# A change to a kernel

A Trainium2 kernel in raw Bass. Each change is traced through the code before it is run; then its result is given, and at the end why.

## The inputs

From the reference program:

~~~python
D_MODEL = 1024
BATCH = 1
SEQ = 256
DEPTH = 2
CHUNK = 64
EPS = 1e-6
HEAD_DIM = 64
ATTN_WIDTH = D_MODEL // 2
ATTN_HEADS = ATTN_WIDTH // HEAD_DIM
ROPE_DIM = HEAD_DIM // 4
ROPE_THETA = 500000.0
IDX_HEADS = 4
IDX_DIM = 64
IDX_SCALE = (IDX_DIM ** -0.5) * (IDX_HEADS ** -0.5)
TOPK_MAX = 256
QBLOCK = 64
CONV_WIDTH = D_MODEL // 2
CONV_GROUPS = 8
CONV_K = 3
N_BRANCH = 2
MLP_HIDDEN = 4 * D_MODEL
PROJ_SIZES = (ATTN_WIDTH, ATTN_WIDTH, ATTN_WIDTH, IDX_HEADS * IDX_DIM, IDX_DIM, IDX_HEADS,
              CONV_WIDTH, CONV_WIDTH, CONV_WIDTH, N_BRANCH * D_MODEL)
IN_COLS = sum(PROJ_SIZES)
DEPTH_2 = 1
N_HEADS_A = 8
N_KV_A = 2
GROUP_A = N_HEADS_A // N_KV_A
N_HEADS_B = 8
WINDOW = 128
WIN_BLOCK = 128
T5_BUCKETS = 32
T5_MAX_DIST = 128
GRID_W = 64
NA_ROWS = 8
NA_COLS = 16
PEER_HEADS = 8
PEER_KEYS = 128
N_EXPERTS = PEER_KEYS * PEER_KEYS
PEER_QDIM = 256
PEER_HALF = PEER_QDIM // 2
PEER_TOPK = 16
PEER_CHUNK = 128
NEG = -1e30
W_QA = N_HEADS_A * HEAD_DIM
def setup_inputs(seed=0):
    out = dict(first_inputs(seed))
    for name, value in second_inputs(seed + 1).items():
        if name != "x":
            out[name + "_2"] = value
    return out
def setup_inputs(seed=0):
    import zlib
    import numpy as np
    out = dict(_drawn_inputs(seed))
    spreads = {}
    factors = {'norm1_g_2': 4.387,
     'sink_a_2': 64.0,
     'out_norm_a_2': 58.667,
     'out_norm_b_2': 51.328,
     'final_g_2': 23.235,
     'norm2_g_2': 13.419}
    for name, (base, spread) in spreads.items():
        noise = np.random.default_rng([zlib.crc32(name.encode()), seed]).standard_normal(out[name].shape)
        drawn = base * np.exp(spread * noise) if base else spread * noise
        out[name] = __import__('jax').numpy.asarray(drawn.astype(out[name].dtype))
    for name, factor in factors.items():
        out[name] = (out[name] * factor).astype(out[name].dtype)
    return out
~~~

## The kernel

This version passes the check below. Parts that the changes do not touch are left out, as marked.

~~~python
import numpy as np
from contextlib import ExitStack
import concourse.bass as bass
from concourse import mybir
F32 = mybir.dt.float32
F32R = mybir.dt.float32r
U32 = mybir.dt.uint32
ALU = mybir.AluOpType
ACT = mybir.ActivationFunctionType
AX = mybir.AxisListType
ENG = mybir.EngineType
P = 128
T, D = 256, 1024
NT, KD = T // P, D // P
LAYERS = 2
H, DH = 8, 64
W = H * DH
KW = W // P
IH = 4
TOPK = T // 4
CHUNK = 64
TAPS = 3
HID = 4 * D
KH = HID // P
ROPE, ROPE_THETA = DH // 4, 500000.0
EPS = 1e-6
WINDOW, T5_BUCKETS, T5_MAX = 128, 32, 128
GRID_W, NA_ROWS, NA_COLS = 64, 8, 16
ROWS = T // GRID_W
PH, PK, PT = 8, 128, 16
BIAS_W = T + P
T5_W = BIAS_W + P
NA_DR = 2 * ROWS - 1
ROOT_GUESS = float(0x5F3759DF)
BIG = 1e30
OUT_OF_BLOCK = -3.0e38
TAKEN = -3.4e38
PIECE = 1024
RING = 4
AHEAD = 3
N_LAYER = 60 + 2 * KH
N_ADA = 6 * KD
N_MIXER2 = 18 + KD
N_QUERY = 2 * PH
N_PIECES = LAYERS * N_LAYER + N_ADA + N_MIXER2 + N_QUERY + 2 * PK
SEL_PIECES = 8
FIRST = PH * SEL_PIECES + RING
assert N_LAYER % RING == 0 and N_ADA % RING == 0
class Line:
    def __init__(self, eng, sem):
        self.eng, self.sem, self.n, self.seen = eng, sem, 0, {}
    def wait(self, *marks):
        for mark in marks:
            if mark is None:
                continue
            sem, value = mark
            if isinstance(value, int):
                if self.seen.get(sem.name, 0) >= value:
                    continue
                self.seen[sem.name] = value
            self.eng.wait_ge(sem, value)
    def done(self, instruction):
        instruction.then_inc(self.sem, 1)
        self.n += 1
        return self.sem, self.n
    def go(self, marks, method, *args, **kw):
        self.wait(*marks)
        return self.done(method(*args, **kw))
    def restart(self):
        self.n, self.seen = 0, {}
def build(nc, stream, x_in, gains1, gains2, conv_w, b_ada, c_cols, kept_in, rope_in, na_mask_in,
          t5_in, t5_hot, rpb_pad, sinks, sub_keys, gain_out, out):
    ctx = ExitStack()
    with ctx:
        def sb(c, name, shape, dt=F32):
            return c.enter_context(nc.sbuf_tensor(name, shape, dt))
        def sem(name):
            return ctx.enter_context(nc.semaphore(name))
        t5_dram = nc.dram_tensor("t5_by_distance", [1, H * T5_W], F32, kind="Internal").ap()
        t5_rows = nc.dram_tensor("t5_rows", [P, H * T5_W], F32, kind="Internal").ap()
        rpb_rows = nc.dram_tensor("rpb_rows", [GRID_W, H * NA_DR * P], F32, kind="Internal").ap()
        x_dram = nc.dram_tensor("x_parked", [NT, P, D], F32, kind="Internal").ap()
        gate_dram = nc.dram_tensor("gate2_parked", [1, D], F32, kind="Internal").ap()
        raw = sb(ctx, "raw", [P, RING, PIECE])
        w_hi = sb(ctx, "w_hi", [P, RING, PIECE], F32R)
        w_lo = sb(ctx, "w_lo", [P, RING, PIECE], F32R)
        u_hi = sb(ctx, "u_hi", [P, KD, T], F32R)
        u_lo = sb(ctx, "u_lo", [P, KD, T], F32R)
        a_hi = sb(ctx, "a_hi", [P, 2, T], F32R)
        a_lo = sb(ctx, "a_lo", [P, 2, T], F32R)
        kept = sb(ctx, "kept", [P, 2 * P + PT])
        ident, iota, iota16 = kept[:, 0:P], kept[:, P:2 * P], kept[:, 2 * P:2 * P + PT]
        st = sb(ctx, "st", [P, 10, NT])
        c_col, c_tmp = sb(ctx, "c_col", [P, KD]), sb(ctx, "c_tmp", [P, 2, KD])
        c_hi, c_lo = sb(ctx, "c_hi", [P, KD], F32R), sb(ctx, "c_lo", [P, KD], F32R)
        c_col = c_col[:, :]
        bank = [ctx.enter_context(nc.psum_tensor(f"bank{i}", [P, 512], F32)) for i in range(8)]
        landed = [sem(f"landed{i}") for i in range(RING)]
        s_hi = sem("s_hi")
        s_split = sem("s_split")
        s_used = sem("s_used")
        s_relu = sem("s_relu")
        s_act = sem("s_act")
        s_kept, s_gain0, s_gain, s_cw, s_rope, s_c = (sem(n) for n in (
            "s_kept", "s_gain0", "s_gain", "s_cw", "s_rope", "s_c"))
        s_t5, s_t5w, s_t5b, s_na, s_gain2, s_bada, s_sink, s_naw, s_sk = (sem(n) for n in (
            "s_t5", "s_t5w", "s_t5b", "s_na", "s_gain2", "s_bada", "s_sink", "s_naw", "s_sk"))
        s_x = [sem(f"s_x{i}") for i in range(2 * NT)]
        s_t5c = sem("s_t5c")
        s_park, s_back, s_out = sem("s_park"), sem("s_back"), sem("s_out")
        s_d = sem("s_d")
        s_z, s_chain, s_ha, s_hb, s_g, s_m, s_ah, s_al = (sem(n) for n in (
            "s_z", "s_chain", "s_ha", "s_hb", "s_g", "s_m", "s_ah", "s_al"))
        PE = Line(nc.tensor, sem("s_pe"))
        AC = Line(nc.scalar, sem("s_ac"))
        VE = Line(nc.vector, sem("s_ve"))
        lines = (PE, AC, VE)
        compute = bass.OrderedEngineSet([ENG.PE, ENG.Activation, ENG.DVE])
        V, S, M, G = nc.vector, nc.scalar, nc.tensor, nc.gpsimd
        at = {"piece": 0, "quads": 0}
        def dyn(k):
            return at["quads"] * k
        def split(c):
            s = c % RING
            nc.scalar.wait_ge(landed[s], dyn(16) + 16 * (c // RING + 1))
            if c >= RING:
                nc.scalar.wait_ge(s_used, dyn(RING) + (c - RING + 1))
            nc.scalar.activation(w_hi[:, s, :], raw[:, s, :], ACT.Copy).then_inc(s_hi, 1)
            nc.vector.wait_ge(s_hi, dyn(RING) + (c + 1))
            nc.vector.tensor_tensor(w_lo[:, s, :], raw[:, s, :], w_hi[:, s, :].bitcast(F32),
                                    ALU.subtract).then_inc(s_split, 1)
        def next_piece(last=False):
            c = at["piece"]
            at["piece"] = c + 1
            if not last:
                split(c + AHEAD)
            nc.tensor.wait_ge(s_split, dyn(RING) + (c + 1))
            return c % RING
        def used(instruction):
            instruction.then_inc(s_used, 1)
            return s_used, dyn(RING) + at["piece"]
        def mm3(o, lh, ll, rh, rl, start, stop):
            M.matmul(o, lh, rh, start=start, stop=False, skip_group_check=True)
            M.matmul(o, lh, rl, start=False, stop=False, skip_group_check=True)
            return M.matmul(o, ll, rh, start=False, stop=stop, skip_group_check=True)
        def piece_b(o, rhs_hi, rhs_lo, kt=KD, parts=1, last=False):
            s = next_piece(last)
            for part in range(parts):
                for k in range(kt):
                    col = (part * kt + k) * P
                    i = mm3(o[part], w_hi[:, s, col:col + P], w_lo[:, s, col:col + P],
                            rhs_hi[:, k, :], rhs_lo[:, k, :], k == 0, k == kt - 1)
            return used(i)
        def piece_a(o, lhs, ks, width, first, final):
            s = next_piece()
            for j, k in enumerate(ks):
                for tt in range(NT):
                    lh, ll = (u[:, k, tt * P:(tt + 1) * P] for u in lhs)
                    for n in range(width // 512):
                        col = j * width + n * 512
                        i = mm3(o[tt][n], lh, ll, w_hi[:, s, col:col + 512],
                                w_lo[:, s, col:col + 512], first and j == 0,
                                final and j == len(ks) - 1)
            return used(i)
        def run(steps):
            for _ in steps:
                pass
        ss_marks, norm_late, scales = [], [], []
        free = {}
        def take(i):
            PE.wait(*free.get(i, ()))
        def restart_lines():
            nc.multi_engine_barrier(compute)
            for line in lines:
                line.eng.sem_clear(line.sem)
                line.restart()
            nc.multi_engine_barrier(compute)
            free.clear()
            scales[:] = [None]
        def transposes(b, sources, marks):
            take(b)
            PE.wait(*marks)
            for j, src in enumerate(sources):
                i = M.transpose(bank[b][:, j * P:(j + 1) * P], src, ident)
            return PE.done(i)
        def split_bank(src, hi, lo, mark, extra=()):
            m = AC.go((mark, *extra), S.activation, hi, src, ACT.Copy)
            return VE.go((m, mark), V.tensor_tensor, lo, src, hi.bitcast(F32), ALU.subtract), m
        def inverse_root(ss, width, n):
            v, minus_half, y, t = (ss[:, j, 0:n] for j in (1, 2, 3, 4))
            m = VE.go(ss_marks, V.tensor_scalar, v, ss[:, 0, 0:n], 1.0 / width, EPS, ALU.mult, ALU.add)
            m1 = VE.go((m,), V.tensor_scalar, y.bitcast(U32), v.bitcast(U32), -0.5, ROOT_GUESS,
                       ALU.mult, ALU.add)
            m = VE.go((m,), V.tensor_scalar, minus_half, v, -0.5, None, ALU.mult)
            VE.wait(m1)
            for _ in range(3):
                m = VE.go((m,), V.tensor_tensor, t, y, y, ALU.mult)
                m = VE.go((m,), V.tensor_tensor, t, t, minus_half, ALU.mult)
                m = VE.go((m,), V.scalar_tensor_tensor, y, t, 1.5, y, ALU.add, ALU.mult)
            return m
        def row_scales(x, junk, marks):
            for tt in range(NT):
                for n in range(2):
                    cols = slice(n * 512, (n + 1) * 512)
                    m = AC.go((marks[tt][n],), S.activation, junk[:, tt, cols], x[:, tt, cols],
                              ACT.Square, accum_out=st[:, 5 + n, tt:tt + 1])
                yield
            m = VE.go((m,), V.tensor_tensor, st[:, 0, :], st[:, 5, :], st[:, 6, :], ALU.add)
            ss_marks[:] = [m]
            scales[:] = [inverse_root(st, D, NT)]
            yield
        def norm_to_u(x, xn, gain, marks, shift=None):
            yield from row_scales(x, xn, marks)
            yield from scaled_to_u(x, xn, gain, shift)
        def scaled_to_u(x, xn, gain, shift=None):
            r = scales[0]
            for tt in range(NT):
                for g in range(KD // 4):
                    cols = slice(g * 512, (g + 1) * 512)
                    m = VE.go((r,), V.scalar_tensor_tensor, xn[:, tt, cols], x[:, tt, cols],
                              st[:, 3, tt:tt + 1], gain[:, cols], ALU.mult, ALU.mult)
                    if shift is not None:
                        m = VE.go((m,), V.tensor_tensor, xn[:, tt, cols], xn[:, tt, cols],
                                  shift[:, cols], ALU.add)
                    b = (6, 7, 0, 1)[2 * tt + g]
                    t = transposes(b, [xn[:, tt, k * P:(k + 1) * P] for k in range(4 * g, 4 * g + 4)],
                                   (m,))
                    rows = slice(tt * P, (tt + 1) * P)
                    m1 = AC.go((t,), S.activation, u_hi[:, 4 * g:4 * g + 4, rows],
                               bank[b][:, :].rearrange("p (k n) -> p k n", k=4), ACT.Copy)
                    pending = (b, g, rows, m1, t)
# ... lines 232 to 235 left out
            while norm_late:
                m2 = lower(*norm_late.pop(0))
            PE.wait(m1, m2)
        def lower(b, g, rows, m1, t):
            dst = u_lo[:, 4 * g:4 * g + 4, rows]
            m = VE.go((m1, t), V.tensor_tensor, dst, bank[b][:, :].rearrange("p (k n) -> p k n", k=4),
                      u_hi[:, 4 * g:4 * g + 4, rows].bitcast(F32), ALU.subtract)
            free[b] = (m1, m)
            return m
        def add_to_x(x, mark):
            out_marks = [[None, None], [None, None]]
            for tt in range(NT):
                for n in range(2):
                    b = 2 * tt + n
                    cols = x[:, tt, n * 512:(n + 1) * 512]
                    m = VE.go((mark,), V.tensor_tensor, cols, cols, bank[b][:, :], ALU.add)
                    free[b] = (m,)
                    out_marks[tt][n] = m
            return out_marks
        def acc_banks():
            for b in range(4):
                take(b)
            return [[bank[0][:, :], bank[1][:, :]], [bank[2][:, :], bank[3][:, :]]]
        SAME_GROUP = [slice(h, h + 2) for h in range(0, H, 2)]
        SAME_PARITY = [slice(h, h + 3, 2) for h in (0, 1, 4, 5)]
        def attention(tt, nk, q, k, v, bias, bias_mark, buf, o, marks, pairs, sink=None):
            p, pt = buf["p"], buf["pt"]
            mx, nm, sm, ri, es = (buf["rows"][:, j, :] for j in range(5))
            for hp in range(H // 2):
                sbank = buf["score_banks"][hp]
                take(sbank)
                PE.wait(*marks)
                for e, h in enumerate(range(H)[pairs[hp]]):
                    i = M.matmul(bank[sbank][:, e * nk:(e + 1) * nk], q(h), k(h), start=True, stop=True,
                                 skip_group_check=True)
                m = PE.done(i)
                m = VE.go((m, *bias_mark, buf.get("p_free")), V.scalar_tensor_tensor,
                          p[:, pairs[hp], 0:nk],
# ... lines 274 to 286 left out
            if sink is not None:
                e_m = AC.go((m,), S.activation, es, es, ACT.Exp)
            for h in range(H):
                m1 = AC.go((m,), S.activation, p[:, h, 0:nk], p[:, h, 0:nk], ACT.Exp,
                           bias=nm[:, h:h + 1], accum_out=sm[:, h:h + 1])
                if h % 3 == 2:
# ... lines 293 to 300 left out
            for kt in range(nk // P):
                for g in range(2):
# ... lines 303 to 309 left out
                    else:
                        e1 = AC.go((t, buf.get("pt_free")), S.activation, dst, src, ACT.Copy)
                    free[b] = (e1,)
                    PE_marks = buf.setdefault("pt_marks", {})
# ... lines 314 to 316 left out
            buf["p_free"] = t
            PE.wait(*buf["pt_marks"].values())
            b = buf["turn_banks"][0]
            take(b)
            for h in range(H):
                for kt in range(nk // P):
                    i = M.matmul(bank[b][:, h * DH:(h + 1) * DH], pt[:, kt, h, :], v(kt, h),
                                 start=kt == 0, stop=kt == nk // P - 1, skip_group_check=True)
            t = PE.done(i)
            buf["pt_free"] = t
            yield
# ... lines 328 to 332 left out
        def weave(main, side, every=1):
            for n, _ in enumerate(main):
                for _ in range(every):
                    next(side, None)
            for _ in side:
                pass
        ph1 = ctx.enter_context(ExitStack())
        x = sb(ph1, "x", [P, NT, D])
        xn = sb(ph1, "xn", [P, NT, D])
        buf = {"p": sb(ph1, "p", [P, H, T]), "pt": sb(ph1, "pt", [P, NT, H, P]),
               "rows": sb(ph1, "rows", [P, 5, H]), "score_banks": (0, 1, 2, 3), "turn_banks": (6, 7)}
# ... lines 344 to 346 left out
        ph1a = ph1.enter_context(ExitStack())
        gains = sb(ph1a, "gains", [P, 2 * LAYERS, D])
        rope = sb(ph1a, "rope", [P, 2, 2 * T])
        turn = sb(ph1a, "turn", [P, P])
        cw_all = sb(ph1a, "cw_all", [P, LAYERS, KW * TAPS])
        cw = sb(ph1a, "cw", [P, KW, TAPS])
        gate = sb(ph1a, "gate", [P, 2 * KD, T])
# ... lines 354 to 358 left out
        rot = sb(ph1a, "rot", [P, 2, 2 * T])
        cc = sb(ph1a, "cc", [P, 2, 2 * T])
        prod = sb(ph1a, "prod", [P, KW, T + TAPS - 1])
        yc = sb(ph1a, "yc", [P, KW, T])
        o_hi, o_lo = sb(ph1a, "o_hi", [P, KW, T], F32R), sb(ph1a, "o_lo", [P, KW, T], F32R)
        y_hi, y_lo = sb(ph1a, "y_hi", [P, KW, T], F32R), sb(ph1a, "y_lo", [P, KW, T], F32R)
        relu = qT[:, 0:2, :]
        for tt in range(NT):
            for n in range(2):
                cols = slice(n * 512, (n + 1) * 512)
                nc.sync.dma_start(x[:, tt, cols], x_in[tt * P:(tt + 1) * P, cols]).then_inc(
                    s_x[2 * tt + n], 16)
        nc.sync.dma_start(gains[:, 0, :], gains1[0:1, :].partition_broadcast(P).rearrange(
            "p a n -> p (a n)")).then_inc(s_gain0, 16)
        nc.sync.dma_start(kept[:, :], kept_in).then_inc(s_kept, 16)
        for s in range(RING):
            nc.sync.dma_start(raw[:, s, :], stream[s]).then_inc(landed[s], 16)
        def load_piece(i, s):
            nc.sync.wait_ge(s_split, i * RING + (s + 1 - RING))
            nc.sync.dma_start(raw[:, s, :], stream[bass.ds(i * RING + s, 1), :, :].rearrange(
                "a p n -> (a p) n")).then_inc(landed[s], 16)
        with nc.sync.Fori(1, N_PIECES // RING) as i:
            for s in range(RING):
                load_piece(i, s)
        for s in range(N_PIECES % RING):
            load_piece(N_PIECES // RING, s)
        hot = buf["p"][0:DH, 0:2, :].rearrange("p a n -> p (a n)")
        t5 = buf["p"][0:DH, 2, 0:H]
        t5_row = buf["p"][0:H, 3:5, :].rearrange("p a n -> p (a n)")
        G.dma_start(hot, t5_hot).then_inc(s_t5, 16)
        G.dma_start(t5, t5_in).then_inc(s_t5, 16)
        G.dma_start(c_col, c_cols).then_inc(s_c, 16)
        G.dma_start(rope[:, :, :].rearrange("p a n -> p (a n)"), rope_in[:, 0:4 * T]).then_inc(s_rope, 16)
        G.dma_start(turn[:, :], rope_in[:, 4 * T:4 * T + P]).then_inc(s_rope, 16)
        G.dma_start(cw_all[:, :, :], conv_w).then_inc(s_cw, 16)
        nc.vector.memset(prod[:, :, 0:TAPS - 1], 0.0)
        t = PE.go(((s_t5, 32),), M.matmul, bank[7][0:H, :], t5, hot, start=True, stop=True)
        V.wait_ge(*t)
        V.tensor_copy(t5_row, bank[7][0:H, :]).then_inc(s_t5c, 1)
        G.wait_ge(s_t5c, 1)
        G.dma_start(t5_dram.rearrange("a (h n) -> (a h) n", h=H), t5_row).then_inc(s_t5w, 16)
        G.wait_ge(s_used, 2 * RING)
        G.dma_start(gains[:, 1:, :], gains1[1:, :].partition_broadcast(P)).then_inc(s_gain, 16)
        G.dma_start(rpb_rows, rpb_pad.partition_broadcast(GRID_W).rearrange("p a n -> p (a n)")
                    ).then_inc(s_naw, 16)
        G.wait_ge(s_t5w, 16)
        G.dma_start(t5_rows, t5_dram.partition_broadcast(P).rearrange("p a n -> p (a n)")).then_inc(s_t5w, 16)
        m = AC.go(((s_c, 16),), S.activation, c_tmp[:, 0, :], c_col, ACT.Sigmoid)
        m = VE.go((m, (s_c, 16)), V.tensor_tensor, c_tmp[:, 1, :], c_tmp[:, 0, :], c_col, ALU.mult)
        split_bank(c_tmp[:, 1, :], c_hi[:, :], c_lo[:, :], m)
        for c in range(AHEAD):
            split(c)
        AC.wait((s_kept, 16))
        PE.wait((s_kept, 16))
        run(row_scales(x, xn, [[(x_sem, 16) for x_sem in s_x[2 * tt:2 * tt + 2]] for tt in range(NT)]))
        VE.wait((s_gain0, 16), *[(x_sem, 16) for x_sem in s_x])
        with nc.Fori(0, LAYERS, engines=compute) as layer:
            at["quads"] = layer * (N_LAYER // RING)
            restart_lines()
            buf.pop("p_free", None), buf.pop("pt_free", None)
            run(scaled_to_u(x, xn, gains[:, bass.ds(layer * 1, 1), :].rearrange("p a n -> p (a n)")))
            cw_m = VE.go(((s_cw, 16),), V.tensor_copy, cw[:, :, :].rearrange("p a b -> p (a b)"),
                         cw_all[:, bass.ds(layer * 1, 1), :].rearrange("p a n -> p (a n)"))
            U = (u_hi, u_lo)
            got = {}
            def main_part():
                take(4)
                m = piece_b([bank[4][:, 0:T]], *U)
                got["iwT"] = AC.go((m,), S.activation, iwT[0:32, :], bank[4][0:32, 0:T], ACT.Copy)
                free[4] = (got["iwT"],)
                yield
                plan = [("iq", iqT, 0, 2), ("ik", ikT, 0, 1), ("k", kT, 0, 2), ("k", kT, 2, 2),
                        ("q", qT, 0, 2), ("q", qT, 2, 2)]
                for n, (name, dst, f, parts) in enumerate(plan):
                    b = 5 - n % 2
                    take(b)
                    for e in range(parts):
                        m = piece_b([bank[b][:, e * T:(e + 1) * T]], *U)
                        if e < parts - 1:
                            yield
                    d = dst[:, :] if name == "ik" else dst[:, f:f + 2, :].rearrange("p a n -> p (a n)")
                    m = AC.go((m,), S.activation, d, bank[b][:, 0:parts * T], ACT.Copy)
                    free[b] = (m,)
                    got[name, f] = m
                    yield
                take(0), take(1)
                for g in range(KD // 2):
                    m = piece_a([[bank[0][:, :]], [bank[1][:, :]]], U, (2 * g, 2 * g + 1), 512,
                                g == 0, g == KD // 2 - 1)
                    if g < KD // 2 - 1:
                        yield
                for tt in range(NT):
                    mv = AC.go((m,), S.activation, v_sb[:, tt, :], bank[tt][:, :], ACT.Copy)
                    free[tt] = (mv,)
                got["v"] = mv
                yield
                for f in (0, 2):
                    for name in ("cC", "ch"):
# ... lines 457 to 461 left out
                        if name == "cC":
                            mc = AC.go((m, got.get("prod")), S.activation, cc[:, 0, :], bank[b][:, :],
                                       ACT.Copy)
                            free[b] = (mc,)
# ... lines 466 to 490 left out
                for f in range(0, 2 * KD, 2):
# ... lines 492 to 495 left out
                    m = piece_b([bank[b][:, T:2 * T]], *U)
                    m = AC.go((m,), S.activation, gate[:, f:f + 2, :].rearrange("p a n -> p (a n)"),
                              bank[b][:, :], ACT.Tanh, scale=0.5)
                    free[b] = (m,)
                    got["gate"] = m
                    yield
                    if f in (2, 4):
                        cols = slice(f - 2, f)
                        got["y"] = split_bank(yc[:, cols, :], y_hi[:, cols, :], y_lo[:, cols, :],
                                              y_marks.pop(0))
            def rope_of(name, dst, f, parts, b):
                n = parts * T
                d = dst[:, :] if name == "ik" else dst[:, f:f + 2, :].rearrange("p a n -> p (a n)")
                PE.wait(got[name, f], (s_rope, 32))
                VE.wait((s_rope, 32))
                take(b)
                t = PE.done(M.matmul(bank[b][:, 0:n], turn[:, :], d, start=True, stop=True))
                r = rot[:, b - 6, 0:n]
                m = VE.go((t, got.get(("rot", b))), V.tensor_tensor, r, bank[b][:, 0:n],
# ... lines 515 to 520 left out
            def side_part():
                for _ in range(4):
                    yield
                take(6)
                PE.wait(got["iwT"])
                for tt in range(NT):
                    i = M.transpose(bank[6][:, tt * 32:tt * 32 + 32], iwT[0:32, tt * P:(tt + 1) * P],
                                    ident[0:32, 0:32])
                t = PE.done(i)
                iw_m = VE.go((t,), V.tensor_scalar, iw[:, :, :],
                             bank[6][:, 0:64].rearrange("p (t n) -> p t n", t=2)[:, :, 0:IH],
# ... lines 532 to 537 left out
                for tt in range(NT):
                    nk = (tt + 1) * P
                    PE.wait(got["iq", 0, "r"], got["ik", 0, "r"])
                    b = (2, 3)
                    for h in range(IH):
# ... lines 543 to 546 left out
                        i = M.matmul(bank[bb][:, (h // 2) * nk:(h // 2 + 1) * nk],
                                     iqT[r0:r0 + DH, h // 2, tt * P:(tt + 1) * P],
                                     ikT[r0:r0 + DH, 0:nk], start=True, stop=True,
                                     skip_group_check=True)
                    t = PE.done(i)
                    m = t
                    sc = score[:, tt, 0:nk]
# ... lines 554 to 583 left out
                yield
                VE.wait((s_t5w, 16))
                ready = [got[n, f, "r"] for n in "qk" for f in (0, 2)] + [got["v"]]
                for tt in range(NT):
                    nk = (tt + 1) * P
                    def rows(tensor, h, cols):
                        return tensor[(h % 2) * DH:(h % 2 + 1) * DH, h // 2, cols]
# ... lines 591 to 599 left out
                    cols = slice(tt * P, (tt + 1) * P)
                    m2, m1 = split_bank(bank[7][:, :].rearrange("p (k n) -> p k n", k=KW),
                                        o_hi[:, :, cols], o_lo[:, :, cols], t)
                    free[7] = (m1, m2)
                    got["o"] = (m1, m2)
                    yield
            weave(main_part(), side_part())
            u_read = (s_used, dyn(RING) + at["piece"])
            PE.wait(*got["o"], *got["y"])
            merged, u_marks = [], []
            def split_merged(g):
                src = cc[:, g % 2, :].rearrange("p (a n) -> p a n", a=2)
                hi, lo = u_hi[:, 2 * g:2 * g + 2, :], u_lo[:, 2 * g:2 * g + 2, :]
                m1 = AC.go((merged[g], u_read), S.activation, hi, src, ACT.Copy, scale=0.5)
                m2 = VE.go((m1, merged[g]), V.scalar_tensor_tensor, lo, src, 0.5, hi.bitcast(F32),
                           ALU.mult, ALU.subtract)
                got["cc", g % 2] = m2
                u_marks.append((m1, m2))
            for g in range(KD // 2):
                pb = 4 + g % 2
                pc = 6 + g % 2
                take(pb)
                ma = piece_b([bank[pb][:, 0:T], bank[pb][:, T:2 * T]], o_hi, o_lo, KW, 2)
                take(pc)
                mc = piece_b([bank[pc][:, 0:T], bank[pc][:, T:2 * T]], y_hi, y_lo, KW, 2)
                e = g % 2
                g0 = gate[:, 2 * g:2 * g + 2, :].rearrange("p a n -> p (a n)")
                g1 = gate[:, KD + 2 * g:KD + 2 * g + 2, :].rearrange("p a n -> p (a n)")
                m = VE.go((ma, got["gate"], got.get(("cc", e))), V.scalar_tensor_tensor, cc[:, e, :],
                          g0, 1.0, bank[pb][:, :], ALU.add, ALU.mult)
                free[pb] = (m,)
                m1 = VE.go((mc,), V.scalar_tensor_tensor, rot[:, e, :], g1, 1.0, bank[pc][:, :],
                           ALU.add, ALU.mult)
                free[pc] = (m1,)
                m = VE.go((m, m1), V.tensor_tensor, cc[:, e, :], cc[:, e, :], rot[:, e, :], ALU.add)
                merged.append(m)
                if g:
                    split_merged(g - 1)
            split_merged(KD // 2 - 1)
            acc = acc_banks()
            for k in range(KD):
                PE.wait(*u_marks[k // 2])
                m = piece_a(acc, U, (k,), D, k == 0, k == KD - 1)
            m = add_to_x(x, m)
            VE.wait((s_gain, 16))
            run(norm_to_u(x, xn, gains[:, bass.ds(layer * 1 + LAYERS, 1), :].rearrange(
                "p a n -> p (a n)"), m))
            acc = acc_banks()
            take(4), take(5)
            def up(q, tile, first=False):
                if not first:
                    nc.tensor.wait_ge(s_act, (tile - 2) * 3 + 1)
                m = piece_b([bank[4 + q][:, 0:T]], *U)
                nc.scalar.wait_ge(*m)
                if not first:
                    nc.scalar.wait_ge(s_act, (tile - 2) * 3 + 3)
                nc.scalar.activation(relu[:, q, :], bank[4 + q][:, 0:T], ACT.Relu).then_inc(s_relu, 1)
                nc.vector.wait_ge(s_relu, tile + 1)
                nc.vector.tensor_tensor(relu[:, q, :], relu[:, q, :], bank[4 + q][:, 0:T],
                                        ALU.mult).then_inc(s_act, 1)
                nc.vector.wait_ge(s_act, tile * 3 + 1)
                if not first:
                    nc.vector.wait_ge(s_used, m[1] + 1)
                nc.vector.tensor_copy(a_hi[:, q, :], relu[:, q, :]).then_inc(s_act, 1)
                nc.vector.wait_ge(s_act, tile * 3 + 2)
                nc.vector.tensor_tensor(a_lo[:, q, :], relu[:, q, :], a_hi[:, q, :].bitcast(F32),
                                        ALU.subtract).then_inc(s_act, 1)
            def down(q, tile, first, last):
                nc.tensor.wait_ge(s_act, tile * 3 + 3)
                s = next_piece()
                for tt in range(NT):
                    for n in range(2):
                        i = mm3(acc[tt][n], a_hi[:, q, tt * P:(tt + 1) * P],
                                a_lo[:, q, tt * P:(tt + 1) * P], w_hi[:, s, n * 512:(n + 1) * 512],
                                w_lo[:, s, n * 512:(n + 1) * 512], first, last)
                return used(i)
            tile0 = layer * KH
            up(0, tile0 + 0, True)
            up(1, tile0 + 1, True)
            for q in range(2):
                up(q, tile0 + 2 + q)
                down(q, tile0 + q, q == 0, False)
            base = at["piece"]
            quads = at["quads"]
            with nc.Fori(0, KH // 2 - 2, engines=compute) as i:
                at["quads"] = quads + i
                for q in range(2):
                    up(q, tile0 + i * 2 + (4 + q))
                    down(q, tile0 + i * 2 + (2 + q), False, False)
            at["quads"], at["piece"] = quads, base + (KH - 4) * 2
            for q in range(2):
                m = down(q, tile0 + KH - 2 + q, False, q == 1)
            run(row_scales(x, xn, add_to_x(x, m)))
            assert at["piece"] == N_LAYER
        at["quads"], at["piece"] = 0, LAYERS * N_LAYER
        restart_lines()
        ph1a.close()
        ph1b = ph1.enter_context(ExitStack())
        gains_b = sb(ph1b, "gains_b", [P, 4, D])
        ada = sb(ph1b, "ada", [P, 6, D])
        bias_a, bias_b = sb(ph1b, "bias_a", [P, H, BIAS_W]), sb(ph1b, "bias_b", [P, H, BIAS_W])
        na_mask = sb(ph1b, "na_mask", [P, GRID_W])
        sink = sb(ph1b, "sink", [P, H])
        kaT, vaT = sb(ph1b, "kaT", [P, T]), sb(ph1b, "vaT", [P, T])
        va = sb(ph1b, "va", [P, NT, P])
        qbT = sb(ph1b, "qbT", [P, KW, T])
        ob_sb = sb(ph1b, "ob_sb", [P, NT, W])
        p2, rows2 = sb(ph1b, "p2", [P, H, T]), sb(ph1b, "rows2", [P, 5, H])
        junk = sb(ph1b, "junk", [P, 2, W])
        def after_tile(n):
            G.wait_ge(s_relu, (LAYERS - 1) * KH + n)
        after_tile(1)
        G.wait_ge(s_naw, 16)
        G.wait_ge(s_t5w, 32)
        G.dma_start(gains_b[:, :, :], gains2.partition_broadcast(P)).then_inc(s_gain2, 16)
        for g in range(6):
            after_tile(4 + 2 * g)
            G.dma_start(ada[:, g, :], b_ada[g:g + 1, :].partition_broadcast(P).rearrange(
                "p a n -> p (a n)")).then_inc(s_bada, 16)
        after_tile(16)
        G.dma_start(bias_a[:, :, :], bass.AP(tensor=t5_rows.tensor, offset=P - 1,
                                             ap=[[H * T5_W - 1, P], [T5_W, H], [1, BIAS_W]])
                    ).then_inc(s_t5b, 16)
        G.dma_start(na_mask[:, :], na_mask_in).then_inc(s_na, 16)
        G.dma_start(sink[:, :], sinks.partition_broadcast(P)).then_inc(s_sink, 16)
        row = H * NA_DR * P
        for half in range(2):
            for h in range(H):
                if h % 2 == 0:
                    after_tile(18 + 4 * half + h // 2)
                G.dma_start(
                    bias_b[half * GRID_W:(half + 1) * GRID_W, h, :].rearrange("p (q c) -> p q c", c=GRID_W),
                    bass.AP(tensor=rpb_rows.tensor, offset=(h * NA_DR + 1 - half) * P + GRID_W - 1,
                            ap=[[row - 1, GRID_W], [P, BIAS_W // GRID_W], [1, GRID_W]])).then_inc(s_na, 16)
        def ada_group(g):
            b = (4, 5)
            take(b[0]), take(b[1])
            for k in range(KD):
                s = next_piece()
                for n in range(2):
                    i = mm3(bank[b[n]][:, :], c_hi[:, k:k + 1].to_broadcast([P, P]),
                            c_lo[:, k:k + 1].to_broadcast([P, P]),
                            w_hi[:, s, n * 512:(n + 1) * 512], w_lo[:, s, n * 512:(n + 1) * 512],
                            k == 0, k == KD - 1)
                m = used(i)
                if k < KD - 1:
                    yield
            for n in range(2):
                cols = ada[:, g, n * 512:(n + 1) * 512]
                mm = VE.go((m, (s_bada, 96)), V.tensor_tensor, cols, cols, bank[b[n]][:, :], ALU.add)
# ... lines 750 to 753 left out
        def first_norms():
            for tt in range(NT):
                m = VE.go((scales[0], (s_gain2, 16)), V.scalar_tensor_tensor, x[:, tt, :], x[:, tt, :],
                          st[:, 3, tt:tt + 1], gains_b[:, 0, :], ALU.mult, ALU.mult)
                got["x", tt] = m
                yield
            yield from row_scales(x, xn, [[got["x", tt]] * 2 for tt in range(NT)])
        def next_norm():
            m = VE.go((got["ada", 1], (s_gain2, 16)), V.scalar_tensor_tensor, ada[:, 1, :],
                      ada[:, 1, :], 1.0, gains_b[:, 1, :], ALU.add, ALU.mult)
            VE.wait(m)
            yield from scaled_to_u(x, xn, ada[:, 1, :], ada[:, 0, :])
            bb = bias_b[:, :, :].rearrange("p h (q c) -> p (h q) c", c=GRID_W)
            got["bias_b"] = VE.go(
                ((s_na, 16 * (1 + 2 * H)),), V.tensor_tensor, bb, bb,
                na_mask[:, :].unsqueeze(1).to_broadcast([P, H * BIAS_W // GRID_W, GRID_W]), ALU.add)
        def ada_groups(*groups):
            for g in groups:
                yield from ada_group(g)
        weave(ada_groups(0, 1), first_norms())
        run(next_norm())
        U = (u_hi, u_lo)
        buf.pop("p_free", None), buf.pop("pt_free", None)
        buf2 = {"p": p2, "pt": xn[:, :, :].rearrange("p t (h n) -> p t h n", h=H), "rows": rows2,
                "score_banks": (2, 3, 2, 3), "turn_banks": (7, 2)}
        buf["score_banks"], buf["turn_banks"] = (0, 1, 0, 1), (6, 0)
        LAG = 2
        def main2():
            plan = [(kaT, None, 1, "ka"), (qT, 0, 2, "qa"), (qT, 2, 2, "qa"), (vaT, None, 1, "va"),
                    (kT, 0, 2, "kb"), (kT, 2, 2, "kb"), (qbT, 0, 2, "qb"), (qbT, 2, 2, "qb")]
            for n, (dst, f, parts, name) in enumerate(plan):
# ... lines 785 to 790 left out
                d = dst[:, :] if f is None else dst[:, f:f + 2, :].rearrange("p a n -> p (a n)")
                m = AC.go((m,), S.activation, d, bank[b][:, 0:parts * T], ACT.Copy)
                free[b] = (m,)
                got[name] = m
# ... lines 795 to 801 left out
            for tt in range(NT):
                mv = AC.go((m,), S.activation, v_sb[:, tt, :], bank[4 + tt][:, :], ACT.Copy)
                free[4 + tt] = (mv,)
            got["vb"] = mv
# ... lines 806 to 808 left out
        def mixed(tt, src, k0, cols, buf, c):
            sst = st[:, :, c:c + 1]
            m = AC.go((buf["done"],), S.activation, junk[:, c, :], src[:, tt, :], ACT.Square,
                      accum_out=sst[:, 0, :])
            ss_marks[:] = [m]
# ... lines 814 to 820 left out
            rows = slice(tt * P, (tt + 1) * P)
            m2, m1 = split_bank(bank[b][:, :].rearrange("p (k n) -> p k n", k=KW),
                                u_hi[:, k0:k0 + KW, rows], u_lo[:, k0:k0 + KW, rows], t,
                                (got["u_read"],))
# ... lines 825 to 827 left out
        def va_part():
            take(7)
            PE.wait(got["va"])
            for tt in range(NT):
                i = M.transpose(bank[7][:, tt * P:(tt + 1) * P], vaT[:, tt * P:(tt + 1) * P], ident)
            t = PE.done(i)
            va_mark = VE.go((t,), V.tensor_copy, va[:, :, :].rearrange("p a n -> p (a n)"),
                            bank[7][:, 0:NT * P])
            free[7] = (va_mark,)
            got["vat"] = va_mark
        def bias_of(table, tt):
            return lambda heads: table[:, heads, P * (1 - tt):P * (1 - tt) + T]
# ... lines 840 to 874 left out
        weave(main2(), side2())
        PE.wait(*(m for marks in got["mix"] for m in marks))
        acc = acc_banks()
        for k in range(KD):
# ... lines 879 to 881 left out
        for tt in range(NT):
            for n in range(2):
                cols = slice(n * 512, (n + 1) * 512)
                b = 2 * tt + n
                m = VE.go((last, got["ada", 4]), V.tensor_tensor, xn[:, tt, cols], bank[b][:, :],
                          ada[:, 2, cols], ALU.mult)
                free[b] = (m,)
                m = VE.go((m,), V.tensor_tensor, x[:, tt, cols], x[:, tt, cols], xn[:, tt, cols], ALU.add)
                x_marks[tt][n] = m
        AC.wait(m)
        S.dma_start(x_dram.rearrange("t p d -> p t d"), x[:, :, :]).then_inc(s_park, 16)
        def second_norm():
            m = VE.go((), V.scalar_tensor_tensor, ada[:, 4, :], ada[:, 4, :], 1.0, gains_b[:, 2, :],
                      ALU.add, ALU.mult)
            VE.wait(m)
            yield from row_scales(x, xn, x_marks)
        weave(ada_groups(5), second_norm())
        run(scaled_to_u(x, xn, ada[:, 4, :], ada[:, 3, :]))
        AC.wait((s_bada, 96), got["ada", 5])
        S.dma_start(gate_dram, ada[0:1, 5, :]).then_inc(s_park, 16)
        ph1.close()
        Z = sb(ctx, "Z", [P, PK * T])
        sel = sb(ctx, "sel", [P, 3, T])
        GROUP = 4
# ... lines 906 to 910 left out
        def tail(n):
            at_tail[0] += n
            assert at_tail[0] <= PK * T
            return Z[:, at_tail[0] - n:at_tail[0]]
# ... lines 915 to 923 left out
        smx = tail(2 * NT * PH).rearrange("p (a n) -> p a n", a=2)
        AC.wait((s_park, 32))
        VE.wait((s_park, 32))
        for f in range(0, N_QUERY, 2):
# ... lines 928 to 930 left out
            m = piece_b([bank[b][:, T:2 * T]], *U)
            m = AC.go((m,), S.activation, qhT[:, f:f + 2, :].rearrange("p a n -> p (a n)"),
                      bank[b][:, :], ACT.Copy)
            free[b] = (m,)
            if f == 0:
                S.dma_start(skT, sub_keys).then_inc(s_sk, 16)
        PE.wait(m, (s_sk, 16))
        for h in range(PH):
            b = h % 4
            take(b)
            for tt in range(NT):
                for side in range(2):
                    i = M.matmul(bank[b][:, (2 * tt + side) * PK:(2 * tt + side + 1) * PK],
                                 qhT[:, 2 * h + side, tt * P:(tt + 1) * P], skT[:, 2 * h + side, :],
                                 start=True, stop=True, skip_group_check=True)
            t = PE.done(i)
            m = VE.go((t,), V.tensor_copy, scores[:, h, :], bank[b][:, :])
            free[b] = (m,)
        take(0), take(1), take(2), take(3), take(4), take(5)
        VE.wait(m)
        CH = Line(nc.vector, s_chain)
        S.sem_inc(s_z, 2)
        def expert_up(q, tile):
            nc.tensor.wait_ge(s_z, tile + 1)
            m = piece_b([bank[4 + q][:, 0:T]], *U)
            nc.scalar.wait_ge(*m)
            nc.scalar.activation(Z[:, bass.ds(tile * T, T)], bank[4 + q][:, 0:T],
                                 ACT.Gelu_apprx_tanh).then_inc(s_z, 1)
# ... lines 959 to 1020 left out
            def ups():
                for j in range(SEL_PIECES):
                    expert_up(j % 2, h * SEL_PIECES + j)
                    yield
# ... lines 1025 to 1029 left out
        def weigh():
            b4 = best.rearrange("p t (h k) -> p (t h) k", k=PT)
            m = VE.go((), V.tensor_tensor, cand[:, 0:NT * P].rearrange("p (g k) -> p g k", k=PT), b4,
                      b4[:, :, 0:1].to_broadcast([P, NT * PH, PT]), ALU.subtract)
            m = AC.go((m,), S.activation, best.rearrange("p t n -> p (t n)"), cand[:, 0:NT * P], ACT.Exp)
            yield
            m = VE.go((m,), V.tensor_reduce, smx[:, 0, :], b4, AX.X, ALU.add)
# ... lines 1037 to 1039 left out
            yield
            PE.wait(m)
            for a, src in enumerate((best, rowcol[:, 0, :, :], rowcol[:, 1, :, :])):
                for tt in range(NT):
# ... lines 1044 to 1050 left out
        def ups2():
            for j in range(RING):
                expert_up(j % 2, n0 + j)
                yield
        scores_read = VE.done(V.memset(rows_a[:, 0, 0, 0:1], 0.0))
        AC.wait(scores_read)
        weave(ups2(), weigh())
        AC.wait(got["sel"])
        VE.wait(got["sel"])
        byt = Z[:, :].rearrange("p (j t) -> p t j", t=T)
        total = T // GROUP
        def rows(q, g, cols):
            n = cols.stop - cols.start
            for e in range(GROUP):
                V.tensor_scalar(rows_a[:, q, e, :], iota, sel[:, 1, bass.ds(g * GROUP + e, 1)],
                                sel[:, 0, bass.ds(g * GROUP + e, 1)], ALU.is_equal, ALU.mult)
            V.tensor_tensor(rows_b[:, q, :, 0:n], iota[:, cols].unsqueeze(1).to_broadcast([P, GROUP, n]),
                            sel[:, 2, bass.ds(g * GROUP, GROUP)].unsqueeze(2).to_broadcast([P, GROUP, n]),
                            ALU.is_equal).then_inc(s_ha, 1)
        def maps(q, g, done, cols, ahead=True):
            n = cols.stop - cols.start
            if ahead:
                rows(1 - q, g + 1, cols)
            M.wait_ge(s_ha, g + (done + 1))
            for e in range(GROUP):
                ins = M.matmul(bank[6 + q][:, e * n:(e + 1) * n], rows_a[:, q, e, :],
                               rows_b[:, q, e, 0:n], start=True, stop=True, skip_group_check=True)
            ins.then_inc(s_g, 1)
        def apply(q, g, done, cols):
            n = cols.stop - cols.start
            V.wait_ge(s_g, g + (done + 1))
            zt = byt[:, bass.ds(g * GROUP, GROUP), cols]
            V.tensor_tensor(zt, zt, bank[6 + q][:, 0:GROUP * n].rearrange("p (t j) -> p t j", t=GROUP),
                            ALU.mult).then_inc(s_m, 1)
# ... lines 1085 to 1110 left out
        def weighted(q, tile, read):
            zj = Z[:, bass.ds(tile * T, T)]
            if read is not None:
                S.wait_ge(s_used, read)
            S.activation(a_hi[:, q, :], zj, ACT.Copy).then_inc(s_ah, 1)
            V.wait_ge(s_ah, tile + 1)
            V.tensor_tensor(a_lo[:, q, :], zj, a_hi[:, q, :].bitcast(F32), ALU.subtract).then_inc(s_al, 1)
        def expert_down(q, tile, first=False, last=False, more=True):
            if more:
                weighted(1 - q, tile + 1, dyn(RING) + at["piece"])
            s = next_piece(at["piece"] + AHEAD >= N_PIECES)
            M.wait_ge(s_al, tile + 1)
            for tt in range(NT):
                for n in range(2):
                    ins = mm3(acc[tt][n], a_hi[:, q, tt * P:(tt + 1) * P],
                              a_lo[:, q, tt * P:(tt + 1) * P], w_hi[:, s, n * 512:(n + 1) * 512],
                              w_lo[:, s, n * 512:(n + 1) * 512], first, last)
            return used(ins)
# ... lines 1129 to 1155 left out
        at["quads"], at["piece"] = quads, piece + PK - total - RING
        S.wait_ge(s_used, N_PIECES - PK // 2)
        S.wait_ge(s_al, PK // 2)
        xr = Z[:, 0:NT * D].rearrange("p (t n) -> p t n", t=NT)
        g2, gf = Z[:, NT * D:(NT + 1) * D], Z[:, (NT + 1) * D:(NT + 2) * D]
        yo = Z[:, (NT + 2) * D:(2 * NT + 2) * D].rearrange("p (t n) -> p t n", t=NT)
        S.dma_start(xr, x_dram.rearrange("t p d -> p t d")).then_inc(s_back, 16)
        S.dma_start(g2, gate_dram.partition_broadcast(P).rearrange("p a n -> p (a n)")).then_inc(s_back, 16)
        S.dma_start(gf, gain_out.partition_broadcast(P).rearrange("p a n -> p (a n)")).then_inc(s_back, 16)
        for j in range(RING):
            n = PK - RING + j
# ... lines 1167 to 1171 left out
        for tt in range(NT):
# ... lines 1173 to 1180 left out
        for tt in range(NT):
# ... lines 1182 to 1188 left out
def pieces_b(w):
    k, f = w.shape[0] // P, w.shape[1] // P
    return w.reshape(k, P, f, P).transpose(2, 1, 0, 3).reshape(f, P, k * P)
def pieces_b4(w):
    return w.reshape(KW, P, KD // 2, 2, P).transpose(2, 1, 3, 0, 4).reshape(KD // 2, P, PIECE)
def pieces_a(w):
    return w.reshape(-1, P, w.shape[1])
def pieces_v(w):
    return w.reshape(KD // 2, 2, P, W).transpose(0, 2, 1, 3).reshape(KD // 2, P, PIECE)
def interleaved(up, down):
    order = [up[0], up[1]]
    for j in range(KH - 2):
        order += [up[j + 2], down[j]]
    return np.stack(order + [down[KH - 2], down[KH - 1]])
# ... lines 1203 to 1223 left out
def kept_table():
    row = np.arange(P, dtype=np.float32)
    return np.concatenate([np.eye(P, dtype=np.float32), np.tile(row, (P, 1)),
                           np.tile(row[:PT], (P, 1))], 1)
# ... lines 1228 to 1254 left out
def na_column_mask():
    c = np.arange(GRID_W)
    start = np.clip(c - NA_COLS // 2, 0, GRID_W - NA_COLS)
    seen = (c[None, :] >= start[:, None]) & (c[None, :] < start[:, None] + NA_COLS)
    return np.tile(np.where(seen, 0.0, -BIG).astype(np.float32), (2, 1))
def kernel(**inputs):
# ... lines 1261 to 1289 left out
    args = {k: nc.dram_tensor(k, v.shape, F32, kind="ExternalInput").ap() for k, v in arrays.items()}
    out = nc.dram_tensor("out", (T, D), F32, kind="ExternalOutput").ap()
# ... lines 1292 to 1295 left out
~~~

## The check

Each version is built for the chip and then run in the instruction-level simulator with its race detector on. The run must end, and the outputs must be finite and agree with the reference within bounds. A version can fail by a data race, a semaphore race, a deadlock, NaN or inf, wrong values, a read of memory that it has not written, or a refusal by the build. The simulator fills memory that was never written with NaN and refuses most reads of bytes that still belong to an earlier tile. The race detector takes semaphore waits and drains, with what follows from them, as order. Queue order serves between TensorE's matmuls and transposes, except in the row-tile case below; on another engine it does not order a compute instruction's write after an earlier compute instruction's read, whatever the distance. It also counts as data races, when nothing orders them, two engines on one PSUM bank and 32-partition quadrant, reads included; two matmuls from different row tiles of one tiling mode into one bank and quadrant; and two Pool instructions in which different Q7 cores both read or both write the same 16 partitions, the cores being counted from each operand's start partition. A wait on an engine's compute instruction covers its earlier compute instructions. Most reads of SBUF or PSUM bytes last written under another tensor's name are refused, padding included.

## Change 1, to the kernel above

~~~diff
--- before.py
+++ after.py
@@ -106,6 +106,7 @@
         s_t5, s_t5w, s_t5b, s_na, s_gain2, s_bada, s_sink, s_naw, s_sk = (sem(n) for n in (
             "s_t5", "s_t5w", "s_t5b", "s_na", "s_gain2", "s_bada", "s_sink", "s_naw", "s_sk"))
         s_x = [sem(f"s_x{i}") for i in range(2 * NT)]
+        s_t5r = sem("s_t5r")
         s_t5c = sem("s_t5c")
         s_park, s_back, s_out = sem("s_park"), sem("s_back"), sem("s_out")
         s_d = sem("s_d")
@@ -392,26 +393,33 @@
         G.dma_start(turn[:, :], rope_in[:, 4 * T:4 * T + P]).then_inc(s_rope, 16)
         G.dma_start(cw_all[:, :, :], conv_w).then_inc(s_cw, 16)
         nc.vector.memset(prod[:, :, 0:TAPS - 1], 0.0)
+        run(row_scales(x, xn, [[(x_sem, 16) for x_sem in s_x[2 * tt:2 * tt + 2]] for tt in range(NT)]))
+        VE.wait((s_gain0, 16), *[(x_sem, 16) for x_sem in s_x])
+        PE.wait((s_kept, 16))
         t = PE.go(((s_t5, 32),), M.matmul, bank[7][0:H, :], t5, hot, start=True, stop=True)
         V.wait_ge(*t)
         V.tensor_copy(t5_row, bank[7][0:H, :]).then_inc(s_t5c, 1)
         G.wait_ge(s_t5c, 1)
         G.dma_start(t5_dram.rearrange("a (h n) -> (a h) n", h=H), t5_row).then_inc(s_t5w, 16)
-        G.wait_ge(s_used, 2 * RING)
-        G.dma_start(gains[:, 1:, :], gains1[1:, :].partition_broadcast(P)).then_inc(s_gain, 16)
-        G.dma_start(rpb_rows, rpb_pad.partition_broadcast(GRID_W).rearrange("p a n -> p (a n)")
-                    ).then_inc(s_naw, 16)
+        def after_piece(n):
+            G.wait_ge(s_used, n)
+        for g in range(1, 2 * LAYERS):
+            after_piece(4 + 4 * g)
+            G.dma_start(gains[:, g, :], gains1[g:g + 1, :].partition_broadcast(P).rearrange(
+                "p a n -> p (a n)")).then_inc(s_gain, 16)
         G.wait_ge(s_t5w, 16)
-        G.dma_start(t5_rows, t5_dram.partition_broadcast(P).rearrange("p a n -> p (a n)")).then_inc(s_t5w, 16)
-        m = AC.go(((s_c, 16),), S.activation, c_tmp[:, 0, :], c_col, ACT.Sigmoid)
-        m = VE.go((m, (s_c, 16)), V.tensor_tensor, c_tmp[:, 1, :], c_tmp[:, 0, :], c_col, ALU.mult)
-        split_bank(c_tmp[:, 1, :], c_hi[:, :], c_lo[:, :], m)
+        for j in range(8):
+            after_piece(20 + 4 * j)
+            n = GRID_W // 8
+            G.dma_start(rpb_rows[j * n:(j + 1) * n], rpb_pad.partition_broadcast(n).rearrange(
+                "p a n -> p (a n)")).then_inc(s_naw, 16)
+        for j in range(8):
+            after_piece(20 + 4 * (8 + j))
+            n = P // 8
+            G.dma_start(t5_rows[j * n:(j + 1) * n], t5_dram.partition_broadcast(n).rearrange(
+                "p a n -> p (a n)")).then_inc(s_t5r, 16)
         for c in range(AHEAD):
             split(c)
-        AC.wait((s_kept, 16))
-        PE.wait((s_kept, 16))
-        run(row_scales(x, xn, [[(x_sem, 16) for x_sem in s_x[2 * tt:2 * tt + 2]] for tt in range(NT)]))
-        VE.wait((s_gain0, 16), *[(x_sem, 16) for x_sem in s_x])
         with nc.Fori(0, LAYERS, engines=compute) as layer:
             at["quads"] = layer * (N_LAYER // RING)
             restart_lines()
@@ -641,7 +649,7 @@
                 PE.wait(*u_marks[k // 2])
                 m = piece_a(acc, U, (k,), D, k == 0, k == KD - 1)
             m = add_to_x(x, m)
-            VE.wait((s_gain, 16))
+            VE.wait((s_gain, 48))
             run(norm_to_u(x, xn, gains[:, bass.ds(layer * 1 + LAYERS, 1), :].rearrange(
                 "p a n -> p (a n)"), m))
             acc = acc_banks()
@@ -706,11 +714,14 @@
         ob_sb = sb(ph1b, "ob_sb", [P, NT, W])
         p2, rows2 = sb(ph1b, "p2", [P, H, T]), sb(ph1b, "rows2", [P, 5, H])
         junk = sb(ph1b, "junk", [P, 2, W])
+        m = AC.go(((s_c, 16),), S.activation, c_tmp[:, 0, :], c_col, ACT.Sigmoid)
+        m = VE.go((m, (s_c, 16)), V.tensor_tensor, c_tmp[:, 1, :], c_tmp[:, 0, :], c_col, ALU.mult)
+        split_bank(c_tmp[:, 1, :], c_hi[:, :], c_lo[:, :], m)
         def after_tile(n):
             G.wait_ge(s_relu, (LAYERS - 1) * KH + n)
         after_tile(1)
-        G.wait_ge(s_naw, 16)
-        G.wait_ge(s_t5w, 32)
+        G.wait_ge(s_naw, 16 * 8)
+        G.wait_ge(s_t5r, 16 * 8)
         G.dma_start(gains_b[:, :, :], gains2.partition_broadcast(P)).then_inc(s_gain2, 16)
         for g in range(6):
             after_tile(4 + 2 * g)
~~~

### Trace

1. The hunks, in order.
 - Hunk 1 adds the semaphore `s_t5r`.
 - Hunk 2, first part: `row_scales`, the `VE.wait` on `s_gain0`/`s_x` and `PE.wait((s_kept, 16))` move ahead of the T5 matmul on `bank[7]`. `AC.wait((s_kept, 16))` is dropped.
 - Hunk 2, second part: the gains load becomes three DMAs on `s_gain`, `rpb_rows` eight on `s_naw`, `t5_rows` eight on `s_t5r`, each behind a `s_used` threshold. The sigmoid, product and `split_bank` that fill `c_tmp`, `c_hi`, `c_lo` are removed here.
 - Hunk 3: the wait on `s_gain` goes from 16 to 48.
 - Hunk 4: the three `c_*` lines appear after the layer loop, and the waits become `s_naw` 128 and `s_t5r` 128.

2. The semaphore is one more `sem(...)` call. The printed names come to well under a hundred, against the 256 per core that the Trainium skill's overview gives. Closed.

3. Does the moved `row_scales` block or race? ACT waits `s_x[...]` at 16, squares `x` into `xn`, and accumulates into `st[:, 5..6]`. VectorE adds, then runs `inverse_root`, each step waiting on an earlier mark. Neither needs PE or Pool, so no cycle forms. PE then waits `s_kept` 16 and `s_t5` 32, both DMA counts (two DMAs of 16 on `s_t5`). `V.wait_ge(*t)` orders the copy out of `bank[7]`, and Pool waits `s_t5c` before its DMA reads `t5_row`. All of this lies before the first `restart_lines()`. Closed.

4. Does ACT lose protection without `AC.wait((s_kept, 16))`? The printed ACT instructions do not read `kept`. PE reads `ident` and still waits. VectorE reads `iota` much later, after compute barriers in which PE takes part, and PE has already waited for `s_kept`. Closed by `PE.wait((s_kept, 16))` followed by `nc.multi_engine_barrier(compute)`.

5. The gains rows. For g = 1, 2, 3 the thresholds are 8, 12, 16. `gains[:, g, :]` is [128, 1024], matching the broadcast row. Layer 0 first reads row 0 (`s_gain0`). Its second norm reads row 2, after `VE.wait((s_gain, 48))`. 48 is the full sum of three DMAs, so it cannot be met early. Layer 1 reads row 1 afterwards. Could Pool and VectorE wait on each other? The projections and merge pieces before that norm number 60, so `s_used` passes 16 without needing `s_gain`. No deadlock.

6. The DRAM tables. For `rpb_rows`, n = 8, rows 0-7 up to 56-63, thresholds 20 to 48. For `t5_rows`, n = 16, rows 0-15 up to 112-127, thresholds 52 to 80. One layer makes 188 uses (60 + 2*32*2), so all are reached in layer 0. `G.wait_ge(s_t5w, 16)` still precedes the reads of `t5_dram`. Readers of the tables come after `s_naw` 128 and `s_t5r` 128, the full sums of eight. `VE.wait((s_t5w, 16))` before attention still protects `t5_row` inside `p`. The slices are disjoint. Closed.

7. The moved `c_*` block. Its own chain is sound: ACT waits `s_c` 16 and writes `c_tmp[:, 0]`. VectorE waits for it and writes `c_tmp[:, 1]`. ACT writes `c_hi`. VectorE writes `c_lo` after ACT's mark. These tensors live in `ctx`, so `ph1a.close()` does not touch them. The reader remains: which wait brings PE to `c_hi` and `c_lo`? The marks that `split_bank` returns are discarded in both versions.

8. Order in the earlier version: the `c_lo` write stood on VectorE before `for c in range(AHEAD): split(c)`. Every `s_split` count came after it, so any PE wait on `s_split` covered `c_lo`. It covered `c_hi` too, since VectorE had waited for ACT. The barriers in the loop covered them again. Moving the block takes away all of that.

9. Run the new order at the end of the loop. N_LAYER is 60 + 64 = 124 by the constant's formula (`2 * KH`, KH = 32). Step 6's 188 is therefore corrected to 124: the printed loop has 32 ups and 32 downs, and 60 + 64 = 124. The threshold 80 is still reached in layer 0. Two layers end with piece 247 used. The last `down` calls `next_piece()` with c = 247, which emits `split(250)`. Splits of 248, 249 and 250 thus stand before the final `restart_lines()`, and `s_split` is 251 by the time its barrier is passed.

10. After that barrier ACT and VectorE get the `c_*` chain. On PE the next code is `weave(ada_groups(0, 1), first_norms())`, whose main iterator goes first. In `ada_group(0)`, `take(4)` and `take(5)` wait on nothing, because `free.clear()` ran. At k = 0, c = 248, `split(251)` is issued to ACT and VectorE behind the chain, but PE waits only for `s_split >= 249`, already true. It then issues `mm3(..., c_hi[:, k:k + 1].to_broadcast(...), c_lo...)`. k = 1 needs 250 and k = 2 needs 251, also already true. Only k = 3 needs 252, which VectorE posts after writing `c_lo`.

11. Does anything else hold PE? Between `restart_lines()` and `ada_group` the printed lines give PE no wait: the Pool DMAs concern other tensors, and `first_norms` has VectorE and ACT work. The left-out lines of `ada_group` come after its matmul loop, hence after k = 0. The barrier precedes the writes, so it orders nothing here. The Trainium skill's overview says that engines run in parallel and synchronize only through semaphores. The reads of columns 0, 1 and 2 of `c_hi` and `c_lo` are therefore unordered with ACT's and VectorE's writes of them.

12. What would such a read see? Nothing else writes `c_hi` or `c_lo`, so if PE arrives first it meets unwritten bytes. PE has only a satisfied wait in front of it, while the writers have four dependent instructions. NaN or an unwritten read is thus a likely companion, with the missing order as its cause.

13. Weighing: the Pool loads, the thresholds and the moved norm hold. The fault is the unordered access to `c_hi`/`c_lo` between ACT/VectorE and TensorE at pieces 248 to 250. The missing order exists on every schedule, and no earlier fault was found. The forecast is a data race, with unwritten bytes or NaN as the second possibility.

Verdict before the run: it fails with a data race (chance of passing: 4 in 100).

### Result

The version read memory that it had not written, or went out of bounds.

~~~text
RuntimeError: Attempt to read data for sbuf tensor c_hi (id: 17) accessed memory that's uninitialized
~~~

## Trying a fix

Steps 9 to 12 found this fault. The message names `c_hi` as uninitialized: PE reaches `mm3` at piece 248 on an `s_split` count of 249 that was already met, so `c_hi` is unwritten. The marks of `split_bank` must become PE's wait, at its new place.

~~~diff
--- before.py
+++ after.py
@@ -717,5 +717,5 @@
         m = AC.go(((s_c, 16),), S.activation, c_tmp[:, 0, :], c_col, ACT.Sigmoid)
         m = VE.go((m, (s_c, 16)), V.tensor_tensor, c_tmp[:, 1, :], c_tmp[:, 0, :], c_col, ALU.mult)
-        split_bank(c_tmp[:, 1, :], c_hi[:, :], c_lo[:, :], m)
+        PE.wait(*split_bank(c_tmp[:, 1, :], c_hi[:, :], c_lo[:, :], m))
         def after_tile(n):
             G.wait_ge(s_relu, (LAYERS - 1) * KH + n)
~~~

`split_bank` returns VectorE's mark for `c_lo` and ACT's for `c_hi`, so every later matmul in `ada_group` follows both writes. The block stands after `restart_lines()`, so the marks count from cleared semaphores. The chain needs only `s_c` and earlier ACT and VectorE work, none of it waiting on later PE work, so no deadlock is expected. A fault in the later Pool loads could still have been hidden, but their counts agree. Chance of passing: 93 in 100.

The patched version passed the check.

The run confirms that PE's wait on the two marks is enough for the check; the patched version was not run on a chip. The patch cures the fault and keeps the new place. The first TensorE work behind the wait is the matmuls that read these tensors. "must become PE's wait" is too strong: VectorE's mark alone covers ACT's write, and filling the tensors before the layer loop would also order them. The Pool hunks passed only together.

## Why change 1 failed

The deciding rule comes from the code: a counting wait protects a read only if its count can be reached no earlier than the write. Before the change the fill stood ahead of the first `split(c)` on VectorE, and the loop's barriers followed it, so the `s_split` waits and the barriers both covered PE's read. The Trainium skill's overview says engines synchronize only through semaphores, so a chip could multiply by stale bytes too (not run).

The trace in hindsight. The cause was reached in steps 7 to 12. Step 13 went wrong in its ranking: "The forecast is a data race, with unwritten bytes or NaN as the second possibility." Step 12 had already compared a satisfied wait on PE with a chain of dependent instructions, and had noted that nothing else writes `c_hi`. A read that arrives first therefore meets unwritten bytes. The unordered pair is real, but the message reports the read.

Step 6 also gave 188 uses for one layer; `N_LAYER = 60 + 2 * KH` with KH = 32 is 124, as step 9 corrects. The threshold 80 is reached either way. No second fault showed, and the other moves of the change stand in the patched version.

To carry over. When a one-time producer is moved past the last barrier before its reader, check whether the counting wait in front of the reader was already satisfied by prefetched work. If nothing else writes the buffer, compare the reader's path after the barrier with the writer's chain before choosing between a race and an unwritten read.
